# A change to a kernel

A Trainium2 kernel in raw Bass. Each change is traced through the code before it is run; then its result is given, and at the end why.

## The inputs

From the reference program:

~~~python
D_MODEL = 1024
BATCH = 1
SEQ = 256
DEPTH = 2
HEAD_DIM = 64
RMS_EPS = 1e-6
ROPE_THETA = 10000.0
Q_BLOCK = 128
N_BRANCHES = 3
BRANCH_WIDTH = 512
SSM_WIDTH = BRANCH_WIDTH
SSM_GROUP = 16
SSM_GROUPS = SSM_WIDTH // SSM_GROUP
SSM_STATE = 64
DT_MIN = 0.001
DT_MAX = 0.1
NSA_HEADS = 8
NSA_KV_HEADS = 2
NSA_GROUP = NSA_HEADS // NSA_KV_HEADS
NSA_WIDTH = NSA_HEADS * HEAD_DIM
NSA_KV_COLS = 3 * 2 * NSA_KV_HEADS * HEAD_DIM
NSA_GATE_COLS = 3 * NSA_HEADS
CMP_LEN = 32
CMP_STRIDE = 16
CMP_HIDDEN = 128
SEL_LEN = 64
SEL_TOPK = 16
WINDOW = 512
FORCE_BONUS = 1e6
SB_HEADS = 8
SB_WIDTH = SB_HEADS * HEAD_DIM
D_FF = 2816
CONV_WIDTH = 3
IN_WIDTH = SSM_WIDTH + NSA_WIDTH + NSA_KV_COLS + NSA_GATE_COLS + 3 * SB_WIDTH + N_BRANCHES * D_MODEL
kernel_name = "hybrid_s5_nsa_stickbreak_gated_merge"
~~~

The reference program's inputs, by name, type and shape:

~~~text
x: float32 [1, 256, 1024]
norm_mix: float32 [2, 1024]
w_in: float32 [2, 1024, 6424]
ssm_lam_re: float32 [2, 32, 64]
ssm_lam_im: float32 [2, 32, 64]
ssm_log_step: float32 [2, 32]
ssm_b_re: float32 [2, 32, 64, 16]
ssm_b_im: float32 [2, 32, 64, 16]
ssm_c_re: float32 [2, 32, 16, 64]
ssm_c_im: float32 [2, 32, 16, 64]
ssm_d: float32 [2, 32, 16]
ssm_w_glu: float32 [2, 512, 512]
cmp_w1_k: float32 [2, 32, 64, 128]
cmp_w2_k: float32 [2, 128, 64]
cmp_pos_k: float32 [2, 32, 64]
cmp_w1_v: float32 [2, 32, 64, 128]
cmp_w2_v: float32 [2, 128, 64]
cmp_pos_v: float32 [2, 32, 64]
w_branch: float32 [2, 3, 512, 1024]
w_out: float32 [2, 1024, 1024]
norm_ffn: float32 [2, 1024]
ffn_w_up: float32 [2, 1024, 5632]
ffn_conv_w: float32 [2, 3, 5632]
ffn_conv_b: float32 [2, 5632]
ffn_w_down: float32 [2, 2816, 1024]
norm_final: float32 [1024]
~~~

## The kernel

This version passes the check below. Parts that the changes do not touch are left out, as marked.

~~~python
from contextlib import ExitStack
import concourse.bass as bass
from concourse import mybir
F32 = mybir.dt.float32
F32R = mybir.dt.float32r
ALU = mybir.AluOpType
ACT = mybir.ActivationFunctionType
AX = mybir.AxisListType.X
P = 128
D = 1024
T = 256
DEPTH = 2
KD = D // P
NT = T // P
EPS = 1e-6
HD = 64
SCALE = HD ** -0.5
HEADS = 8
CH = 512
JC = CH // P
GROUPS, STATES, GCH = 32, 64, 16
ST = GROUPS * STATES // P
CMP, CSTR = 32, 16
NC = (T - CMP) // CSTR + 1
L2 = CMP // 2
F = 2816
FT = F // P
STEPS = F // (2 * P)
NEG = -1e30
TWO_PI = 6.283185307179586
PI_HIGH = 6.28125
PI_MID = int((TWO_PI - PI_HIGH) * 2 ** 21) / 2 ** 21
PI_PARTS = (PI_HIGH, PI_MID, TWO_PI - PI_HIGH - PI_MID)
MAGIC = 1.5 * 2 ** 23
C_U, C_Q, C_KV = 0, 512, 1024
C_G = 1792
C_SQ, C_SK, C_SV = 1816, 2328, 2840
C_M = 3352
RING = 3
SLOT = 2048
VG = 2 * P + 3 * HEADS
PLAN = ([("vg", k) for k in range(2)]
# ... lines 43 to 49 left out
C_FFN = len(PLAN)
CHUNKS = C_FFN + 3 * STEPS
assert CHUNKS % RING == 0
SIDES = [2, 2, 1, 1, 1, 1]
I_U, I_FILL = 6, 8
I_Y = I_FILL + 18
I_OUT = I_Y + 6
LOOP = 4
assert 3 + 2 * LOOP == STEPS
PIECE = SLOT // 2
SPLIT = 3
BY_ROW = ({i for i, p in enumerate(PLAN) if p[0] in ("vg", "wide", "branch", "out")}
          | {C_FFN + 4 + 3 * c for c in range(STEPS - 1)} | {CHUNKS - 1})
PIECES = [(i, e) for i in range(CHUNKS) for e in range(2)]
PIECE_OF = {at: s for s, at in reversed(list(enumerate(PIECES)))}
S_U, S_FILL, S_Y, S_OUT, S_FFN = (PIECE_OF[(i, 0)] for i in (I_U, I_FILL, I_Y, I_OUT, C_FFN))
S_K, S_Q = 4, 8
assert len(PIECES) % SPLIT == 0 and S_Y == S_FILL + 36 and S_OUT == S_Y + 12
TURN = 12
FILL = ([("sbq", 0), ("sbq", 1), ("sbk", 0), ("sbk", 1), ("sbv", 0), ("sbv", 1)]
        + [("gate", b, i) for b in (1, 2, 0) for i in range(4)]
        + [("y", 1, i) for i in range(4)] + [("glu", 0), ("glu", 1)] + [("y", 2, i) for i in range(4)])
U_VG, U_K, U_Q, U_U, U_FILL = 0, 2, 4, 6, 8
U_GLU = U_FILL + 22
U_Y = U_FILL + len(FILL)
U_OUT = U_Y + 4
U_FFN = U_OUT + 4
UNITS = U_FFN + 2 * STEPS
assert UNITS % 2 == 0
def ffn_piece(c, n=0):
    return S_FFN + 2 * n + (4 + 6 * (c - 1) if c else 0)
SLOTS = 2 * len(FILL)
NSA = 16
CMP_HID, CMP_OUT, CMP_S, CMP_T = 0, 2, 3, 6
PAIRS = NSA // 2
ROUNDS = [m for m in range(PAIRS) for _ in range(1 + m % 2)]
NSA_S = {5 + (5 * m) // 2: m for m in range(PAIRS)}
NSA_X = {s + 1: m for s, m in NSA_S.items()}
NSA_R = {s + 2: m for s, m in NSA_S.items()}
NSA_T = {s + 3 + e: 3 * (m // 2) + m % 2 + e for s, m in NSA_S.items() for e in range(1 + m % 2)}
NSA_C = {s + 1: r for s, r in NSA_T.items()}
NSA_V = {s + (4 if 0 < m and m % 2 == 0 else 5): m for s, m in NSA_S.items()}
SB_Z = {s: k for k, s in enumerate((25, 29, 34, 39))}
SB_A = {s + 1: k for s, k in SB_Z.items()}
SB_P = {s + 2: k for s, k in SB_Z.items()}
SB_R = {s + 3 + (k == 2): k for s, k in SB_Z.items()}
SB_M = {s + 1: k for s, k in SB_R.items()}
SB_O = {s + 2: k for s, k in SB_R.items()}
SB_D = {s - (k == 0): k for s, k in SB_M.items()}
# ... lines 99 to 102 left out
TABLE = {0: (4, 10, 5, 6), 1: (4, 10, 6, 7), 2: (10, ST, 5, 6), 3: (10, ST, 6, 7)}
OS_SPLIT = {47: 0, 49: 1}
GELU, ON_SPLIT, OB_SPLIT = 42, 34, 46
SPLIT_AT = {q: S_FILL + 2 + q for q in range(1, 37)} | {(32 if j < 7 else 36) + 2 * j: S_Y + j for j in range(3, 10)}
K_ID, K_ROT, K_TRI, K_NEG1 = 0, 128, 256, 384
K_COS, K_SIN = 512, 768
K_MASK = 1024
K_CMASK = 1280
K_PAR = 1312
K_NPAR = 1314
K_HALF = 1316
K_SUM = 1318
K_ALL = 1350
A_D, A_PK, A_PV, A_PKS = 16, 64, 80, 112
L_RE, L_IM, L_ST = 0, 32, 64
B_W0, B_W1, B_PVS = 0, 22 * 2, 96
C_W2, C_B = 0, 44
def constants():
# ... lines 121 to 135 left out
    k[:, K_COS:K_COS + T] = np.tile(cs, (4, 1))
    k[:, K_SIN:K_SIN + T] = np.tile(sn, (4, 1))
# ... lines 138 to 147 left out
def kind_of(i):
    return PLAN[i][0] if i < C_FFN else "ffn"
class Tally:
    def __init__(self, sem, name, per_round, start=0, rounds=DEPTH):
        self.sem, self.name, self.per_round, self.start, self.made = sem, name, per_round, start, 0
        self.total = per_round * rounds
    def up(self, n=1):
        self.made += n
        return n
    def last(self):
        return self.start + self.made
    def at(self, r, k):
        return r * self.per_round + (self.start + k)
def build(nc, x, norm_mix, w_in, ssm_lam_re, ssm_lam_im, ssm_log_step, ssm_b_re, ssm_b_im,
# ... lines 162 to 164 left out
    with ExitStack() as ctx:
        def sb(name, shape, dtype=F32):
            return ctx.enter_context(nc.sbuf_tensor(name, shape, dtype))
        def bank(name):
            return ctx.enter_context(nc.psum_tensor(name, [P, 512], F32))
        tallies = []
        def sem(name, per_round=0, start=0, rounds=DEPTH):
            t = Tally(ctx.enter_context(nc.semaphore(name)), name, per_round, start, rounds)
            tallies.append(t)
            return t
        ring = sb("ring", [P, RING, SLOT])
        kon = sb("kon", [P, K_ALL])
        xr = sb("xr", [P, NT, D])
        hh = sb("hh", [P, KD, T], F32R)
        hl = sb("hl", [P, KD, T], F32R)
# ... lines 180 to 183 left out
        mr = sb("mr", [P, NT, D])
        rstd = sb("rstd", [P, NT])
        ssum = sb("ssum", [P, NT, 2])
        sbias = sb("sbias", [P, NT])
# ... lines 188 to 196 left out
        qr = sb("qr", [P, 4, T])
        kr = sb("kr", [P, 4, T])
        vn = sb("vn", [P, NT, 2, P])
        ng = sb("ng", [P, NT, 3 * HEADS])
# ... lines 201 to 219 left out
        BL = sb("BL", [P, 2, JC, P])
        CL = sb("CL", [P, 2, JC, P])
        s5a = sb("s5a", [P, 2, 2 * T])
        s5x = sb("s5x", [P, 2, T])
        s5i = sb("s5i", [P, 4])
        ends = sb("ends", [P, ST, 4])
        s5h = sb("s5h", [P, 4, 2, T])
        work = sb("work", [P, 3, 2, 2 * T])
        pr = work[:, 0:2]
        pT = work[:, 2]
        sbw = [work[:, e] for e in range(2)]
        sbp = kr[:, :, :].rearrange("p (h b) t -> p h (b t)", h=2)
        s5as = [s5a[:, :, :], *(mr[:, n, :].rearrange("p (c t) -> p c t", c=2) for n in range(2)),
                *(s5h[:, 2 * n:2 * n + 2].rearrange("p n c t -> p n (c t)") for n in range(2)),
                st[:, :, :].rearrange("p (c t) q -> p c (t q)", c=2)]
        s5xs = [s5x[:, :, :], bnat[:, :, :, :].rearrange("p c t i -> p c (t i)")]
        cv = work[:, 0]
        aT = work[:, 1]
        yt = work[:, 2]
        cS = work[:, 2, 0, 0:NSA * NC].rearrange("p (n c) -> p n c", c=NC)
        cP = cE[:, :, 0:NC]
        rt = work[:, 0, 0, :]
        blk = s5a[:, :, :].rearrange("p a b -> p (a b)").rearrange("p (r g n a) -> p r g n a", r=2, g=2, a=L2)
        hp = work[:, 1, 0, :].rearrange("p (r e) -> p r e", r=4)
        bb = s5h[:, 2, :, :].rearrange("p c (t i) -> p c t i", i=GCH)
        bbt = s5h[:, 3, :, :].rearrange("p c (t i) -> p c t i", i=GCH)
        CN = cnat[:, :, :, :].rearrange("p c j q -> p (c j q)").rearrange("p (j q) -> p j q", j=JC)
        bx = gate[:, 0:4, :].rearrange("p a b -> p (a b)").rearrange("p (c t i) -> p c t i", c=2, t=ST)
        cx = gate[:, 4:8, :].rearrange("p a b -> p (a b)").rearrange("p (c j q) -> p c j q", c=2, j=JC)
        tmp_d = [gate[:, 8 + 4 * c:12 + 4 * c, :].rearrange("p a b -> p (a b)").rearrange("p (t n) -> p t n", t=ST)
                 for c in range(2)]
        tmp_p = [s5h[:, 2 * c:2 * c + 2].rearrange("p a b t -> p (a b t)").rearrange("p (t n) -> p t n", t=ST)
                 for c in range(2)]
        gates = gate[:, :, :].rearrange("p a b -> p (a b)").rearrange("p (n t d) -> p n t d", n=3, t=NT)
        xn = gates[:, 2]
        g_next, g_ffn = gates[:, 1, 0], gates[:, 1, 1]
        glu_w = tab[:, 0].rearrange("p t c -> p (t c)").rearrange("p (k n) -> p k n", k=JC)
        def cmp_w(r):
            return (mr, xn)[r].rearrange("p a b -> p (a b)").rearrange("p (a e) -> p a e", e=P)
        pj = [bank(f"pj{i}") for i in range(2)]
        bX = [bank(f"bX{i}") for i in range(2)]
        bY = bank("bY")
        bA = bank("bA")
        bB = bank("bB")
        bO = bank("bO")
        across_banks = [bX[0], bX[1], bA, bB]
        ident_in = sem("ident_in")
        consts_in = sem("consts_in")
        x_in = [sem(f"x_in{i}") for i in range(NT)]
        g_in = [sem(f"g_in{i}", 16, 16 if i else 0) for i in range(2)]
        setup = sem("setup")
        passed = sem("passed")
        out_sent = sem("out_sent")
        landed = [sem(f"landed{i}", 16 * CHUNKS // RING) for i in range(RING)]
        pair_in = [sem(f"pair_in{i}", 16 * n) for i, n in enumerate(SIDES)]
        w_hi = sem("w_hi", len(PIECES))
        w_lo = sem("w_lo", len(PIECES), 6)
        w_used = sem("w_used", len(PIECES), SPLIT)
        cmp_in = [sem(f"cmp_in{i}", 32) for i in range(2)]
        glu_in = sem("glu_in", 16)
        upper_in = [sem(f"upper_in{i}", 16) for i in range(2)]
        lam_in = sem("lam_in")
        lam_turned = sem("lam_turned")
        lam_ready = sem("lam_ready")
        rows_in = sem("rows_in", 16 * 11)
# ... lines 285 to 368 left out
        down_done = sem("down_done", 4)
        ident = kon[:, K_ID:K_ID + P]
        def chunk_at(l, i):
            return landed[i % RING].at(l, 16 * (i // RING + 1))
# ... lines 373 to 406 left out
        def unit(n):
            return pj[n % 2][:, :].rearrange("p (m t) -> p m t", m=2)
        def slot_of(i):
            return ring[:, i % RING, :]
        def nsa_pair(m):
            return m // 2, m % 2, P * (m % 2 + 1)
        xd = x.rearrange("b (t p) d -> p (b t) d", p=P)
        od = out.rearrange("b (t p) d -> p (b t) d", p=P)
        def half(h):
            return slice(CH * h, CH * h + CH)
        def order(n, t, h):
            return 1 + (2 * h + t if n % 2 else 2 * t + h)
        def turned_bank(t, h):
            return across_banks[2 * t + h][:, :].rearrange("p (k c) -> p k c", k=JC)
        def turned(buf, t, k):
            return buf[:, k:k + JC, P * t:P * t + P]
        def of_layers(ap):
            return ap.rearrange("p (l r) -> p l r", l=DEPTH)
        step, lrs, th, mag, sn, sh, kk, t1, red, cs, ar, ai, den, rden, nr, fr, fi, t2 = (s5p[:, n, :] for n in range(18))
        def tiles_of(ap, l):
            return ap[:, ST * l:ST * l + ST]
        def w3(ap):
            return ap.rearrange("p (t o) -> p t o", o=1).broadcast_to([P, ST, GCH])
        block = ctx.enter_context(nc.Block())
        @block.sync
        def _(sp):
            sp.dma_start(xr[:, 0, :], xd[:, 0, :]).then_inc(x_in[0].sem, 16)
            sp.wait_ge(setup.sem, 1)
            sp.sem_inc(passed.sem, 1)
            sp.dma_start(stP[L_RE:L_RE + DEPTH * ST, :], ssm_lam_re.rearrange("l (t w) p -> (l t) (w p)", w=2))\
                .then_inc(lam_in.sem, 16)
            sp.dma_start(stP[L_IM:L_IM + DEPTH * ST, :], ssm_lam_im.rearrange("l (t w) p -> (l t) (w p)", w=2))\
                .then_inc(lam_in.sem, 16)
            for l in range(DEPTH):
                sp.dma_start(lstep[L_ST + 32 * l:L_ST + 32 * l + ST, :],
                             ssm_log_step[l:l + 1].rearrange("l (t w) -> (l t) w", w=2)).then_inc(lam_in.sem, 16)
            sp.dma_start(kon[:, K_ID:K_ID + P], consts[:, K_ID:K_ID + P]).then_inc(ident_in.sem, 16)
            sp.dma_start(g_next, norm_mix[0:1, :].broadcast_to([P, D])).then_inc(g_in[1].sem, 16)
            sp.dma_start(xr[:, 1, :], xd[:, 1, :]).then_inc(x_in[1].sem, 16)
            def row(w, l):
                return w[bass.ds(l, 1)]
            def par_in(dst, src):
                sp.dma_start(dst, src).then_inc(rows_in.sem, rows_in.up(16))
            def mat_in(dst, src):
                sp.dma_start(dst, src).then_inc(mats_in.sem, mats_in.up(16))
            def chunk_split(i):
                return PIECE_OF[(i, 1)] + 1
            def load(l, i):
                kind, *at = PLAN[i]
                dst = slot_of(i)
                k = chunk_split((i - RING) % CHUNKS)
                sp.wait_ge(w_lo.sem, w_lo.at(l, k if i >= RING else k - len(PIECES)))
                sp.sem_inc(passed.sem, 1)
                if kind == "in":
# ... lines 461 to 480 left out
                else:
                    b, h = at
                    dst = dst.rearrange("p (k n) -> p k n", k=JC)
                    w = row(w_branch, l)[:, b, :, half(h)]
                    if b == 1:
                        src = w.rearrange("l (s k p) n -> s p (l k) n", p=HD, s=2)
# ... lines 487 to 491 left out
            def load_cmp(l, r):
                src = row((cmp_w1_k, cmp_w1_v)[r], l).rearrange("l (a b) d e -> (b d) (l a) e", b=2)
                dst = cmp_w(r)
                for a in range(0, L2, L2 // 2):
                    sp.dma_start(dst[:, a:a + L2 // 2], src[:, a:a + L2 // 2])\
                        .then_inc(cmp_in[r].sem, cmp_in[r].up(16))
# ... lines 498 to 527 left out
            def load_mats(l):
                for r, w in enumerate((ssm_b_re, ssm_b_im)):
                    mat_in(bnat[:, r], row(w, l).rearrange("l (t w) p i -> (w p) (l t) i", w=2))
                for r, w in enumerate((ssm_c_re, ssm_c_im)):
                    mat_in(cnat[:, r], row(w, l).rearrange("l (j q) i p -> (q i) (l j) p", j=JC))
                for r, w in enumerate((cmp_w2_k, cmp_w2_v)):
                    mat_in(w2[:, r], row(w, l).rearrange("l e d -> (l e) d"))
            for l in range(DEPTH):
# ... lines 536 to 538 left out
                if l == 0:
                    sp.dma_start(kon[:, P:K_ALL], consts[:, P:K_ALL]).then_inc(consts_in.sem, 16)
                load(l, 3)
                if l == 0:
# ... lines 543 to 547 left out
                for i in range(5, C_FFN):
# ... lines 549 to 555 left out
                    if i == I_Y + 4:
# ... lines 557 to 559 left out
                        sp.dma_start(g_ffn, row(norm_ffn, l).broadcast_to([P, D]))\
                            .then_inc(g_in[0].sem, g_in[0].up(16))
                        after = norm_mix[l + 1:l + 2, :] if l < DEPTH - 1 else norm_final.rearrange("(o d) -> o d", o=1)
                        sp.dma_start(g_next, after.broadcast_to([P, D])).then_inc(g_in[1].sem, g_in[1].up(16))
                    if i == I_Y + 2:
                        sp.wait_ge(h5_ready.sem, h5_ready.at(l, ST))
# ... lines 566 to 589 left out
            for t in range(NT):
                for h in range(2):
                    sp.wait_ge(xn_ready.sem, xn_ready.at(n, 2 * t + h + 1))
                    sp.sem_inc(passed.sem, 1)
                    sp.dma_start(od[:, t, half(h)], xn[:, t, half(h)]).then_inc(out_sent.sem, 16)
            sp.wait_ge(out_sent.sem, 64)
        @block.tensor
        def _(pe):
            def mm(o, a, b, start, stop):
                return nc.tensor.matmul(o, a, b, start=start, stop=stop, skip_group_check=True)
            def tiles(n, lhs, rhs, kt, halves=(0, 1)):
                for m in halves:
                    for k in range(kt):
                        ins = mm(pj[n % 2][:, T * m:T * m + T], lhs(m, k), rhs(k), k == 0, k == kt - 1)
                if 1 in halves:
                    ins.then_inc(unit_done.sem, unit_done.up())
            def piece(l, s, o, turn=0):
                pe.wait_ge(w_lo.sem, w_lo.at(l, s + 1) + turn)
                hi, lo = (w[:, s % SPLIT, :].rearrange("p (k n) -> p k n", k=KD) for w in (wh, wl))
                for k in range(KD):
                    if s == S_FFN and k % JC == 0:
                        pe.wait_ge(h_ready.sem, h_ready.at(l, 11 + k // JC))
                    mm(o, hi[:, k, :], hh[:, k, :], k == 0, False)
                    mm(o, hi[:, k, :], hl[:, k, :], False, False)
                    ins = mm(o, lo[:, k, :], hh[:, k, :], False, k == KD - 1)
                return ins
            def across(l, s, t, o, first, n, start, stop):
                hi, lo = (w[:, s % SPLIT, 0:2 * n].rearrange("p (k n) -> p k n", k=2) for w in (wh, wl))
                c = slice(P * t, P * t + P)
                for k in range(2):
                    mm(o, hl[:, first + k, c], hi[:, k, :], start and k == 0, False)
                    mm(o, hh[:, first + k, c], lo[:, k, :], False, False)
                    ins = mm(o, hh[:, first + k, c], hi[:, k, :], False, stop and k == 1)
                return ins
            def wide(l, s, r, n, first, at=None):
                pe.wait_ge(w_lo.sem, w_lo.at(l, s + 1))
                for t in range(NT):
                    if r == 0:
                        pe.wait_ge(unit_out[t].sem, unit_out[t].at(l, n // 2))
                    if at:
                        pe.wait_ge(h_ready.sem, h_ready.at(l, at[t]))
                    ins = across(l, s, t, pj[t][:, :], first, CH, r == 0, r == 3)
                    if r == 3 and t == 0:
                        ins.then_inc(wide_done.sem, wide_done.up())
                ins.then_inc(w_used.sem, w_used.up())
            def branch_rows(l, s, e, t, n, first):
                if t == 0:
                    pe.wait_ge(w_lo.sem, w_lo.at(l, s + 1))
                if e == 0:
                    pe.wait_ge(unit_out[t].sem, unit_out[t].at(l, n // 2))
                ins = across(l, s, t, pj[t][:, :], first + 2 * e, CH, e == 0, e == 1)
                if t:
                    ins.then_inc(w_used.sem, w_used.up())
                elif e:
                    ins.then_inc(wide_done.sem, wide_done.up())
            def turn(src, t, h):
                for k in range(JC):
                    ins = nc.tensor.transpose(turned_bank(t, h)[:, k, :], src[:, t, CH * h + P * k:CH * h + P * k + P],
                                              ident)
                ins.then_inc(h_turned.sem, h_turned.up())
            def turn_normed(n, t):
                for h in range(2):
                    pe.wait_ge(xn_ready.sem, xn_ready.at(n, 2 * t + h + 1))
                    turn(xn, t, h)
            def turn_merged(l, t, h):
                pe.wait_ge(m_ready.sem, m_ready.at(l, 5 + 2 * h + t))
                turn(mr, t, h)
            def idle(n):
                for _ in range(n):
                    mm(bY[:, 0:P], ident, ident, True, True)
            pe.wait_ge(ident_in.sem, 16)
            idle(10)
            for l in range(DEPTH):
                turn_normed(2 * l, 0)
                if l == 0:
                    pe.wait_ge(step_row.sem, 2)
                    nc.tensor.transpose(bO[:, 0:P], stP, ident).then_inc(lam_turned.sem, 1)
                    idle(4)
                    turn_normed(2 * l, 1)
                idle(4)
                for t in range(NT):
                    pe.wait_ge(unit_out[t].sem, unit_out[t].at(l, 0))
                def vg(s, t):
                    pe.wait_ge(w_lo.sem, w_lo.at(l, s + 1))
                    pe.wait_ge(h_ready.sem, h_ready.at(l, 2 * t + s // 2 + 1))
                    ins = across(l, s, t, pj[t][:, 0:VG], 2 * s, VG, s == 0, s == 3)
                    if t:
                        ins.then_inc(w_used.sem, w_used.up())
                    elif s == 3:
                        ins.then_inc(wide_done.sem, wide_done.up())
# ... lines 680 to 688 left out
                def narrow(n):
                    pe.wait_ge(unit_out[n % 2].sem, unit_out[n % 2].at(l, n // 2))
                    for m in range(2):
                        piece(l, 2 * n + m, pj[n % 2][:, T * m:T * m + T]).then_inc(w_used.sem, w_used.up())
                def rotate(o, src, u):
                    pe.wait_ge(unit_out[u % 2].sem, unit_out[u % 2].at(l, u // 2 + 1))
                    src = src.rearrange("p a b -> p (a b)")
                    mm(o[:, 0:src.shape[1]], kon[:, K_ROT:K_ROT + P], src, True, True)\
                        .then_inc(rot_done.sem, rot_done.up())
                for n in range(U_K, U_U):
                    narrow(n)
                    if n == U_Q:
                        pe.wait_ge(rows_in.sem, rows_in.at(l, 16 * 11))
                        for m, part in enumerate((stA, stB, stC)):
                            nc.tensor.transpose(bY[:, P * m:P * m + P], part, ident)\
                                .then_inc(par_turned.sem, par_turned.up())
                if l == 0:
                    pe.wait_ge(consts_in.sem, 16)
                    pe.wait_ge(lam_ready.sem, 1)
                    pe.wait_ge(step_exp.sem, 1)
                rotate(bO, kr[:, 0:2, :], U_K)
                rotate(bX[1], kr[:, 2:3, :], U_K + 1)
                narrow(U_U)
                rotate(bA, qr[:, 0:2, :], U_Q)
                rotate(bB, qr[:, 2:4, :], U_Q + 1)
                narrow(U_U + 1)
                def filler(q):
# ... lines 716 to 737 left out
                    else:
                        if odd == 0:
                            pe.wait_ge(unit_out[n % 2].sem, unit_out[n % 2].at(l, n // 2))
                        piece(l, S_FILL + q, pj[n % 2][:, T * odd:T * odd + T]).then_inc(w_used.sem, w_used.up())
                def cmp_hidden(r):
                    if r == 0:
                        pe.wait_ge(rot_ready.sem, rot_ready.at(l, 4))
                    pe.wait_ge(cmp_in[r].sem, cmp_in[r].at(l, 32))
                    w = cmp_w(r)
                    pe.wait_ge(blk_ready.sem, blk_ready.at(l, r + 1))
                    for a in range(L2):
                        c = 32 * (a % 4)
                        ins = nc.tensor.matmul((bA, bB)[r][c:c + 32, 0:P],
                                               blk[:, r, :, :, a].rearrange("p g n -> p (g n)"), w[:, a, :],
                                               start=a < 4, stop=a >= L2 - 4, skip_group_check=True, tile_position=(0, c))
                    ins.then_inc(hq_done.sem, hq_done.up())
                def cmp_sum(r):
                    pe.wait_ge(hq_out.sem, hq_out.at(l, r + 1))
                    mm((bA, bB)[r][:, P:P + 32], hp[:, r, :], kon[:, K_SUM:K_SUM + 32], True, True)\
                        .then_inc(hid_done.sem, hid_done.up())
# ... lines 758 to 770 left out
                def cmp_scores():
                    pe.wait_ge(kc_ready.sem, kc_ready.at(l, 1))
                    for i in range(4):
                        for t in range(NT):
                            c = 16 * (NT * i + t)
                            for s in range(2):
                                ins = mm((bA, bO)[s][:, c:c + NC], qr[HD * s:HD * s + HD, i, P * t:P * t + P],
                                         kc[HD * s:HD * s + HD, 0:NC], True, True)
                    ins.then_inc(cs_done.sem, cs_done.up())
                def cmp_turn():
                    pe.wait_ge(cp_ready.sem, cp_ready.at(l, 1))
                    for i in range(4):
                        ins = nc.tensor.transpose(bO[:, P * i:P * i + P],
                                                  cE[:, 4 * i:4 * i + 4, :].rearrange("p a b -> p (a b)"), ident)
                    ins.then_inc(pc_done.sem, pc_done.up())
# ... lines 786 to 799 left out
                def nsa_scores(m):
                    i, t, w = nsa_pair(m)
                    if m == 0:
                        pe.wait_ge(cs_ready.sem, cs_ready.at(l, 1))
                        pe.wait_ge(kc_ready.sem, kc_ready.at(l, 2))
                    else:
                        pe.wait_ge(s_max.sem, s_max.at(l, m))
                    for s in range(2):
                        rows = slice(HD * s, HD * s + HD)
                        ins = mm((bA, bB)[s][:, 0:2 * w], qr[rows, i, P * t:P * t + P], kr[rows, 1:3, 0:w], True, True)
                    ins.then_inc(s_done.sem, s_done.up())
                def nsa_turn(r):
                    m = ROUNDS[r]
                    pe.wait_ge(s_prob.sem, s_prob.at(l, m + 1))
                    if r == 0:
                        pe.wait_ge(pc_ready.sem, pc_ready.at(l, 1))
                    else:
                        pe.wait_ge(t_ready.sem, t_ready.at(l, r))
                    for n in range(4):
                        s, c = (ROUNDS[r - 1] == m, n) if m % 2 else (n // 2, n % 2)
                        ins = nc.tensor.transpose(bO[:, P * n:P * n + P], pr[:, m % 2, int(s), P * c:P * c + P], ident)
                    ins.then_inc(t_done.sem, t_done.up())
                in_y = {"y": 0, "o": 0}
                def y_bank_free():
                    if in_y["y"]:
                        pe.wait_ge(y_used.sem, y_used.at(l, in_y["y"]))
                    if in_y["o"]:
                        pe.wait_ge(on_ready.sem, on_ready.at(l, in_y["o"]))
# ... lines 828 to 857 left out
                def sb_rest(k):
                    pe.wait_ge(z_spm.sem, z_spm.at(l, k + 1))
                    tri, neg1 = kon[:, K_TRI:K_TRI + P], kon[:, K_NEG1:K_NEG1 + P]
                    for e in range(2):
                        z, p = (bA, bB)[e], sbp[:, e, :]
                        mm(z[:, 0:T], tri, p[:, 0:T], False, False)
                        mm(z[:, P:T], neg1, p[:, T:T + P], False, False)
                        ins = mm(z[:, T:T + P], tri, p[:, T:T + P], False, True)
                    ins.then_inc(r_done.sem, r_done.up())
# ... lines 867 to 892 left out
                def s5_outputs(j):
                    pe.wait_ge(h5_ready.sem, h5_ready.at(l, 4 * j + 4))
                    y_bank_free()
                    for k, (w, n, h) in enumerate(((CL[:, 0], 0, 0), (CN, 1, 1), (CL[:, 1], 1, 0), (CL[:, 1], 0, 1))):
                        for e in range(4):
                            r = 32 * e
                            ins = nc.tensor.matmul(bY[r:r + 32, 0:T], w[:, j, r:r + 32],
                                                   s5as[(4 * j + e) % 6][:, n, T * h:T * h + T], start=k == 0, stop=k == 3,
                                                   skip_group_check=True, tile_position=(0, r))
                    ins.then_inc(y_done.sem, y_done.up())
                    in_y["y"] += 1
# ... lines 904 to 964 left out
                def up(s, n, turn=0, times=1):
                    pe.wait_ge(unit_out[n % 2].sem, unit_out[n % 2].at(l, n // 2) + turn * 2)
                    for m in range(2):
                        piece(l, s + m, pj[n % 2][:, T * m:T * m + T], turn * TURN)\
                            .then_inc(w_used.sem, 1)
                        w_used.made += times
                def down(s, k, t, h, start, stop):
                    o, c = across_banks[2 * t + h][:, :], slice(T * k + P * t, T * k + P * t + P)
                    hi, lo = (w[:, (s + k) % SPLIT, half(h)] for w in (wh, wl))
                    mm(o, al[:, c], hi, start, False)
                    mm(o, ah[:, c], lo, False, False)
                    return mm(o, ah[:, c], hi, False, stop)
                def dn(s, c, turn=0, times=1):
                    pe.wait_ge(a_split.sem, a_split.at(l, c + 1) + turn * 2)
                    for k in range(2):
                        pe.wait_ge(w_lo.sem, w_lo.at(l, s + k + 1) + turn * TURN)
                        for t in range(NT):
                            for h in range(2):
                                ins = down(s, k, t, h, times == 1 and c == 0 and k == 0, False)
                        ins.then_inc(w_used.sem, 1)
                        w_used.made += times
                def ffn_step(cc, turn=0, times=1):
                    up(ffn_piece(cc), U_FFN + 2 * cc, turn, times)
                    up(ffn_piece(cc, 1), U_FFN + 2 * cc + 1, turn, times)
                    if cc:
                        dn(ffn_piece(cc, 2), cc - 1, turn, times)
# ... lines 991 to 1013 left out
        def _(a):
            A = nc.scalar.activation
            def square(n, t, h):
                if n:
                    a.wait_ge(x_ready.sem, x_ready.at(n, order(n, t, h)))
                else:
                    a.wait_ge(x_in[t].sem, 16)
                A(xn[:, t, half(h)], xr[:, t, half(h)], ACT.Square, accum_out=ssum[:, t, h:h + 1])\
                    .then_inc(sq_done.sem, sq_done.up())
            def root(n, t):
                a.wait_ge(bias_ready.sem, bias_ready.at(n, t + 1))
                a.wait_ge(sq_done.sem, sq_done.at(n, order(n, t, 1)))
                A(rstd[:, t:t + 1], ssum[:, t, 1:2], ACT.Sqrt, bias=sbias[:, t:t + 1], scale=1.0 / D)\
                    .then_inc(root_ready.sem, root_ready.up())
            def turned_hi(l, n, t, h, k):
                a.wait_ge(h_turned.sem, h_turned.at(l, n))
                A(turned(hh, t, k), turned_bank(t, h), ACT.Copy).then_inc(h_hi.sem, h_hi.up())
            def load_root():
                A(one[:, 0:1], one[:, 1:2], ACT.Sqrt)
            def copy_out(l, n, dst, func=ACT.Copy, scale=1.0):
                t, k = summed(n)
                a.wait_ge(t.sem, t.at(l, k))
                src = unit(n) if len(dst.shape) == 3 else pj[n % 2][:, :]
                A(dst, src, func, scale=scale).then_inc(unit_out[n % 2].sem, unit_out[n % 2].up())
            def split_hi(l, s, turn=0, times=1):
                i = PIECES[s][0]
                a.wait_ge(landed[i % RING].sem, chunk_at(l, i) + turn * 32)
                if kind_of(i) == "branch" and i < I_Y + 2:
                    a.wait_ge(upper_in[i - I_Y].sem, upper_in[i - I_Y].at(l, 16))
                if i < len(SIDES):
                    a.wait_ge(pair_in[i].sem, pair_in[i].at(l, 16 * SIDES[i]))
                a.wait_ge(w_used.sem, w_used.at(l, s + 1 - SPLIT) + turn * TURN)
                src, dst = piece_from(s, wh)
                A(dst, src, ACT.Copy).then_inc(w_hi.sem, 1)
                w_hi.made += times
            a.wait_ge(setup.sem, 5)
            for l in range(DEPTH):
# ... lines 1051 to 1071 left out
                if l == 0:
                    split_hi(l, 1)
                    split_hi(l, 2)
                    a.wait_ge(lam_turned.sem, 1)
                    A(lam, bO[:, 0:L_ST], ACT.Copy).then_inc(lam_ready.sem, 1)
                    A(of_layers(step), bO[:, L_ST:P].rearrange("p (l r) -> p l r", l=DEPTH)[:, :, 0:ST], ACT.Exp)\
                        .then_inc(step_exp.sem, 1)
# ... lines 1079 to 1086 left out
                for t in range(NT):
                    w, k = summed(U_VG + t)
                    a.wait_ge(w.sem, w.at(l, k))
                    A(vn[:, t, :, :].rearrange("p b c -> p (b c)"), pj[t][:, 0:2 * P], ACT.Copy)
                    A(ng[:, t, :], pj[t][:, 2 * P:VG], ACT.Copy).then_inc(unit_out[t].sem, unit_out[t].up())
                    split_hi(l, 5 + t)
                for t in range(NT):
# ... lines 1094 to 1104 left out
                def branch_hi(dst, src):
                    A(hh[:, dst, :], src, ACT.Copy).then_inc(b_hi.sem, b_hi.up())
                for q in range(SLOTS):
# ... lines 1108 to 1110 left out
                    if q - 1 in NSA_V and NSA_V[q - 1] % 2:
                        m = NSA_V[q - 1]
                        a.wait_ge(v_done.sem, v_done.at(l, m + 1))
                        A(oN[:, m // 2, :], bY[:, T:2 * T], ACT.Copy).then_inc(on_ready.sem, on_ready.up())
                    if q in NSA_C:
                        r = NSA_C[q]
                        m = ROUNDS[r]
                        a.wait_ge(t_done.sem, t_done.at(l, r + 1))
                        if m:
                            a.wait_ge(v_done.sem, v_done.at(l, m))
                        A(pT[:, r % 3 // 2, :], bO[:, :], ACT.Copy).then_inc(t_ready.sem, t_ready.up())
                    if q in NSA_X:
                        m = NSA_X[q]
# ... lines 1124 to 1204 left out
                    if q == CMP_OUT:
                        a.wait_ge(kc_done.sem, kc_done.at(l, 1))
                        A(kc[:, 0:NC], bO[:, 0:NC], ACT.Copy).then_inc(kc_ready.sem, kc_ready.up())
                        a.wait_ge(kc_done.sem, kc_done.at(l, 2))
                        for r in range(0, P, 32):
# ... lines 1210 to 1252 left out
                def conv(n, e, tile, turn=0, times=1):
                    t, k = summed(n)
                    a.wait_ge(t.sem, t.at(l, k) + turn * TURN)
                    for m in range(2):
                        ins = A(cv[:, e, T * m:T * m + T], pj[n % 2][:, T * m:T * m + T], ACT.Identity,
                                bias=par[:, 2, bass.ds(tile + (C_B + m), 1)],
                                scale=par[:, 2, bass.ds(tile + (C_W2 + m), 1)])
                    ins.then_inc(cv_last.sem, 1)
                    cv_last.made += times
# ... lines 1262 to 1290 left out
                ffn_step(0, 0)
                ffn_step(1, 1)
                with a.Fori(0, LOOP) as j:
                    ffn_step(j * 2 + 2, 2, j, LOOP)
                    ffn_step(j * 2 + 3, 3, j, LOOP)
                ffn_step(STEPS - 1, STEPS - 1)
            load_root()
            n = 2 * DEPTH
            for t in range(NT):
                square(n, t, 0)
                square(n, t, 1)
                root(n, t)
        @block.vector
        def _(v):
            TT, TS, STT = nc.vector.tensor_tensor, nc.vector.tensor_scalar, nc.vector.scalar_tensor_tensor
            for part in (stP, stA, stB, stC):
                nc.vector.memset(part, 0.0).then_inc(setup.sem, 1)
            nc.vector.memset(one[:, :], 1.0).then_inc(setup.sem, 1)
            nc.vector.memset(cE[:, :, :], 0.0)
            nc.vector.memset(vc[:, :, :], 0.0)
            v.sem_inc(w_lo.sem, w_lo.start)
            v.sem_inc(w_used.sem, w_used.start)
            v.sem_inc(params_free.sem, 1)
            v.sem_inc(unit_out[0].sem, 1)
            v.sem_inc(unit_out[1].sem, 1)
            v.sem_inc(a_split.sem, a_split.start)
            def split_lo(l, s, turn=0, times=1):
                v.wait_ge(w_hi.sem, w_hi.at(l, s + 1) + turn * TURN)
                src, dst = piece_from(s, wl)
                hi = piece_from(s, wh)[1]
                TT(dst, src, hi.bitcast(F32), ALU.subtract).then_inc(w_lo.sem, 1)
                w_lo.made += times
            def norm_bias(n, t):
                v.wait_ge(sq_done.sem, sq_done.at(n, order(n, t, 0)))
                TS(sbias[:, t:t + 1], ssum[:, t, 0:1], 1.0 / D, EPS, ALU.mult, ALU.add)\
                    .then_inc(bias_ready.sem, bias_ready.up())
            def norm_rows(n, t):
                v.wait_ge(root_ready.sem, root_ready.at(n, t + 1))
                nc.vector.reciprocal(rstd[:, t:t + 1], rstd[:, t:t + 1]).then_inc(dve_step.sem, dve_step.up())
                v.wait_ge(dve_step.sem, dve_step.last())
                g, gain = (g_in[0], g_ffn) if n % 2 else (g_in[1], g_next)
                v.wait_ge(g.sem, g.at(n // 2, 16) if n % 2 else g.at(n // 2, 0))
                for h in range(2):
                    STT(xn[:, t, half(h)], xr[:, t, half(h)], rstd[:, t:t + 1], gain[:, half(h)], ALU.mult, ALU.mult)\
                        .then_inc(xn_ready.sem, xn_ready.up())
            def turned_lo(l, n, t, h, k):
                v.wait_ge(h_hi.sem, h_hi.at(l, n))
                TT(turned(hl, t, k), turned_bank(t, h), turned(hh, t, k).bitcast(F32), ALU.subtract)\
                    .then_inc(h_ready.sem, h_ready.up())
            def x_down(l, t, h):
                v.wait_ge(down_done.sem, down_done.at(l, 2 * t + h + 1))
                xq = xr[:, t, half(h)]
                TT(xq, xq, across_banks[2 * t + h][:, :], ALU.add).then_inc(x_ready.sem, x_ready.up())
            def x_out(l, t, h):
                n = U_OUT + 2 * h + t
                w, k = summed(n)
                v.wait_ge(w.sem, w.at(l, k))
                xq = xr[:, t, half(h)]
                STT(xq, pj[t][:, :], 0.5, xq, ALU.mult, ALU.add).then_inc(unit_out[t].sem, unit_out[t].up())
                v.wait_ge(unit_out[t].sem, unit_out[t].at(l, n // 2 + 1))
                v.sem_inc(x_ready.sem, x_ready.up())
            def gate_unit(b, i):
                return U_FILL + FILL.index(("gate", b, i))
            def merge(l, n, b, q):
# ... lines 1355 to 1359 left out
                if b == 1:
                    dst = mr[:, t, half(h)]
                else:
                    k = q if b == 2 else 4 + q
                    if k >= 2:
                        v.wait_ge(m_ready.sem, m_ready.at(l, k - 1))
                    dst = yt[:, k % 2, :]
                STT(dst, gates[:, b, t, half(h)], 1.0, pj[t][:, :], ALU.add, ALU.mult)\
                    .then_inc(unit_out[n % 2].sem, unit_out[n % 2].up())
            def stepped(ins):
                ins.then_inc(dve_step.sem, dve_step.up())
                v.wait_ge(dve_step.sem, dve_step.last())
            def angles():
# ... lines 1373 to 1380 left out
                for part in PI_PARTS:
                    stepped(STT(red, kk, -part, src, ALU.mult, ALU.add))
                    src = red
                TS(red, red, 3.1415925, -3.1415925, ALU.min, ALU.max).then_inc(ang_ready.sem, 1)
            def turns():
# ... lines 1386 to 1389 left out
                stepped(TS(cs, cs, -2.0, 1.0, ALU.mult, ALU.add))
                nc.vector.tensor_copy(tab[:, 0, :, 0], tiles_of(cs, 0))
                nc.vector.tensor_copy(tab[:, 1, :, 0], tiles_of(sn, 0))
                TT(ar, mag, cs, ALU.mult)
                TT(ai, mag, sn, ALU.mult)
# ... lines 1395 to 1436 left out
            for l in range(DEPTH):
# ... lines 1438 to 1532 left out
                def branch_lo(dst, src):
                    v.wait_ge(b_hi.sem, b_split.last() + 1)
                    TT(hl[:, dst, :], src, hh[:, dst, :].bitcast(F32), ALU.subtract)\
                        .then_inc(b_split.sem, b_split.up())
# ... lines 1537 to 1539 left out
                def cmp_softmax():
                    v.wait_ge(cs_done.sem, cs_done.at(l, 1))
                    def per_key(n):
                        return cm[:, n, :].rearrange("p (n o) -> p n o", o=1).broadcast_to([P, NSA, NC])
# ... lines 1544 to 1549 left out
                    v.wait_ge(dve_step.sem, dve_step.last())
                    nc.vector.tensor_reduce(cm[:, 0, :], cS, AX, ALU.max).then_inc(dve_step.sem, dve_step.up())
                    v.wait_ge(dve_step.sem, dve_step.last())
                    TS(cm[:, 0, :], cm[:, 0, :], 0.1 * NEG, None, ALU.max).then_inc(dve_step.sem, dve_step.up())
                    v.wait_ge(dve_step.sem, dve_step.last())
                    TT(cS, cS, per_key(0), ALU.subtract).then_inc(cs_ready.sem, cs_ready.up())
                    v.wait_ge(ce_ready.sem, ce_ready.at(l, 1))
                    nc.vector.tensor_reduce(cm[:, 1, :], cP, AX, ALU.add).then_inc(dve_step.sem, dve_step.up())
                    v.wait_ge(dve_step.sem, dve_step.last())
                    TS(cm[:, 1, :], cm[:, 1, :], 1e-30, None, ALU.max).then_inc(dve_step.sem, dve_step.up())
                    v.wait_ge(dve_step.sem, dve_step.last())
                    nc.vector.reciprocal(cm[:, 1, :], cm[:, 1, :]).then_inc(dve_step.sem, dve_step.up())
                    v.wait_ge(dve_step.sem, dve_step.last())
                    g0 = ng[:, :, :].rearrange("p t (s i b) -> p i s t b", s=2, b=3)
# ... lines 1564 to 1582 left out
                def nsa_sum(m):
                    i, t, w = nsa_pair(m)
                    v.wait_ge(s_exp.sem, s_exp.at(l, m + 1))
                    if m >= 2:
                        v.wait_ge(s_prob.sem, s_prob.at(l, m - 1))
                    g = ginv[:, t, :].rearrange("p (s i b) -> p s i b", s=2, b=3)[:, :, i, 1:3]
                    stepped(STT(rc[:, m % 2, :].rearrange("p (s b) -> p s b", s=2),
                                sm[:, m % 2, :].rearrange("p (s b) -> p s b", s=2), 1e-30, g, ALU.max, ALU.mult))
                    nc.vector.reciprocal(rg[:, m % 2, :], rc[:, m % 2, :]).then_inc(s_rec.sem, s_rec.up())
                def halves(ap, m=4):
                    return ap.rearrange("p (m t) -> p m t", m=m)
                def s5_turn(s):
                    v.wait_ge(x5_done.sem, x5_done.at(l, s // 2 + 1))
                    if s >= 6:
                        v.wait_ge(y_done.sem, y_done.at(l, (s - 6) // 4 + 1))
                    for c in range(2):
                        ins = TT(halves(s5as[s % 6][:, c, :]), halves(bX[s % 2][:, :]),
                                 tab[:, c, s:s + 1, :].broadcast_to([P, 4, P]), ALU.mult)
                    ins.then_inc(x5_used.sem, x5_used.up())
# ... lines 1602 to 1617 left out
                def table_ends():
                    for n, (src, sign) in enumerate(((0, 1.0), (1, 1.0), (1, -1.0), (0, 1.0))):
                        ins = TS(ends[:, :, n], tab[:, src, :, P - 1], sign, None, ALU.mult)
                    stepped(ins)
# ... lines 1622 to 1624 left out
                for q in range(SLOTS):
                    f = q // 2
                    if q - 1 in S5_Y:
                        j = S5_Y[q - 1]
                        v.wait_ge(y_done.sem, y_done.at(l, j + 1))
                        STT(yT[:, j, :], uT[:, j, :], par[:, 0, A_D + j:A_D + j + 1],
                            bY[:, 0:T], ALU.mult, ALU.add).then_inc(y_used.sem, y_used.up())
                    if q - 1 in SB_O:
                        k = SB_O[q - 1]
                        v.wait_ge(o_done.sem, o_done.at(l, k + 1))
                        nc.vector.tensor_copy(oB[:, k, :], bO[:, 0:T]).then_inc(ob_ready.sem, ob_ready.up())
                    if q in NSA_X:
                        nsa_max(NSA_X[q])
# ... lines 1638 to 1766 left out
        def _(g):
            TT = nc.gpsimd.tensor_tensor
            def stepped(ins):
                ins.then_inc(pool_step.sem, pool_step.up())
                g.wait_ge(pool_step.sem, pool_step.last())
            def spread_c(l):
                g.wait_ge(mats_in.sem, mats_in.at(l, 16 * 6))
                if l == 0:
                    g.wait_ge(consts_in.sem, 16)
                for c, mask in enumerate((K_PAR, K_NPAR)):
                    for w in range(2):
                        m = kon[:, mask + w:mask + w + 1].rearrange("p (a b) -> p a b", a=1)
                        ins = TT(cx[:, c, :, STATES * w:STATES * w + STATES], cnat[:, c],
                                 m.broadcast_to([P, JC, STATES]), ALU.mult)
                    ins.then_inc(cx_ready.sem, cx_ready.up())
# ... lines 1782 to 1821 left out
                def add_merged(k, n):
                    g.wait_ge(unit_out[n % 2].sem, unit_out[n % 2].at(l, n // 2 + 1))
                    if k >= 4:
                        g.wait_ge(m_ready.sem, m_ready.at(l, k - 3))
                    m = mr[:, k % 2, half(k % 4 // 2)]
                    TT(m, m, yt[:, k % 2, :], ALU.add)\
                        .then_inc(m_ready.sem, m_ready.up())
                def s5_turn(s):
                    g.wait_ge(x5_used.sem, x5_used.at(l, s + 1))
                    if s >= 2:
                        g.wait_ge(h5_ready.sem, h5_ready.at(l, s - 1))
                    c, n = s5as[s % 6][:, 0, :], s5as[s % 6][:, 1, :]
                    x = s5xs[s % 2]
                    TT(x[:, 0, :], c[:, 0:T], n[:, T:2 * T], ALU.add)
                    TT(x[:, 1, :], c[:, T:2 * T], n[:, 0:T], ALU.subtract).then_inc(x5_turned.sem, x5_turned.up())
                def s5_back(s):
                    g.wait_ge(g5_ready.sem, g5_ready.at(l, s + 1))
                    gs = s5xs[s % 2].rearrange("p c (b t) -> p (c b) t", b=2)
                    for c in range(2):
                        ins = TT(s5as[s % 6][:, c, :].rearrange("p (m t) -> p m t", m=4), gs,
                                 tab[:, c, s:s + 1, :].broadcast_to([P, 4, P]), ALU.mult)
                    ins.then_inc(h5_ready.sem, h5_ready.up())
                def diagonal(ap):
                    d = ap.rearrange("p h (b t) -> p (h b) t", b=2)[:, :, 0:P]
                    g.sem_inc(passed.sem, 1)
                    return nc.gpsimd.affine_select(out=d, in_=d, pattern=[[0, 4], [1, P]], compare_op=ALU.is_gt,
                                                   fill=0.0, base=0, channel_multiplier=-1)
# ... lines 1849 to 1867 left out
                def product(cc, turn=0, times=1):
                    n = U_FFN + 2 * cc + 1
                    g.wait_ge(sg_ready.sem, sg_ready.at(l, cc + 1) + turn * 2)
                    g.wait_ge(unit_out[n % 2].sem, unit_out[n % 2].at(l, n // 2 + 1) + turn * 2)
                    g.wait_ge(a_split.sem, a_split.at(l, cc - 1) + turn * 2)
                    TT(aT[:, cc % 2, :], cv[:, 0, :], cv[:, 1, :], ALU.mult).then_inc(a_ready.sem, 1)
                    a_ready.made += times
# ... lines 1875 to 1895 left out
def kernel(**inputs):
# ... lines 1897 to 1905 left out
    for name in names + ["consts"]:
        a = constants() if name == "consts" else np.ascontiguousarray(inputs[name])
        arrays[f"in_{name}"] = a
        args.append(nc.dram_tensor(f"in_{name}", a.shape, mybir.dt.from_np(a.dtype), kind="ExternalInput").ap())
    args.append(nc.dram_tensor("out", (1, T, D), F32, kind="ExternalOutput").ap())
# ... lines 1911 to 1914 left out
~~~

## The check

Each version is built for the chip and then run in the instruction-level simulator with its race detector on. The run must end, and the outputs must be finite and agree with the reference within bounds. A version can fail by a data race, a semaphore race, a deadlock, NaN or inf, wrong values, a read of memory that it has not written, or a refusal by the build. The simulator fills memory that was never written with NaN and refuses most reads of bytes that still belong to an earlier tile.

## Change 1, to the kernel above

~~~diff
--- before.py
+++ after.py
@@ -233,6 +233,7 @@
                 *(s5h[:, 2 * n:2 * n + 2].rearrange("p n c t -> p n (c t)") for n in range(2)),
                 st[:, :, :].rearrange("p (c t) q -> p c (t q)", c=2)]
         s5xs = [s5x[:, :, :], bnat[:, :, :, :].rearrange("p c t i -> p c (t i)")]
+        ones_row = kr[0:1, 0, 0:P]
         cv = work[:, 0]
         aT = work[:, 1]
         yt = work[:, 2]
@@ -263,10 +264,14 @@
         bB = bank("bB")
         bO = bank("bO")
         across_banks = [bX[0], bX[1], bA, bB]
+        first_gain = [bY[:, :], pj[1][:, :]]
         ident_in = sem("ident_in")
+        g_row = sem("g_row")
+        ones_set = sem("ones_set")
+        g_spread = sem("g_spread")
         consts_in = sem("consts_in")
         x_in = [sem(f"x_in{i}") for i in range(NT)]
-        g_in = [sem(f"g_in{i}", 16, 16 if i else 0) for i in range(2)]
+        g_in = [sem(f"g_in{i}", 16) for i in range(2)]
         setup = sem("setup")
         passed = sem("passed")
         out_sent = sem("out_sent")
@@ -431,6 +436,9 @@
         @block.sync
         def _(sp):
             sp.dma_start(xr[:, 0, :], xd[:, 0, :]).then_inc(x_in[0].sem, 16)
+            sp.dma_start(kon[:, K_ID:K_ID + P], consts[:, K_ID:K_ID + P]).then_inc(ident_in.sem, 16)
+            sp.dma_start(g_next[0:1, :], norm_mix[0:1, :]).then_inc(g_row.sem, 16)
+            sp.dma_start(xr[:, 1, :], xd[:, 1, :]).then_inc(x_in[1].sem, 16)
             sp.wait_ge(setup.sem, 1)
             sp.sem_inc(passed.sem, 1)
             sp.dma_start(stP[L_RE:L_RE + DEPTH * ST, :], ssm_lam_re.rearrange("l (t w) p -> (l t) (w p)", w=2))\
@@ -440,9 +448,6 @@
             for l in range(DEPTH):
                 sp.dma_start(lstep[L_ST + 32 * l:L_ST + 32 * l + ST, :],
                              ssm_log_step[l:l + 1].rearrange("l (t w) -> (l t) w", w=2)).then_inc(lam_in.sem, 16)
-            sp.dma_start(kon[:, K_ID:K_ID + P], consts[:, K_ID:K_ID + P]).then_inc(ident_in.sem, 16)
-            sp.dma_start(g_next, norm_mix[0:1, :].broadcast_to([P, D])).then_inc(g_in[1].sem, 16)
-            sp.dma_start(xr[:, 1, :], xd[:, 1, :]).then_inc(x_in[1].sem, 16)
             def row(w, l):
                 return w[bass.ds(l, 1)]
             def par_in(dst, src):
@@ -656,9 +661,13 @@
                 turn(mr, t, h)
             def idle(n):
                 for _ in range(n):
-                    mm(bY[:, 0:P], ident, ident, True, True)
+                    mm(bO[:, 2 * P:3 * P], ident, ident, True, True)
             pe.wait_ge(ident_in.sem, 16)
             idle(10)
+            pe.wait_ge(ones_set.sem, 1)
+            pe.wait_ge(g_row.sem, 16)
+            for h in range(2):
+                mm(first_gain[h], ones_row, g_next[0:1, half(h)], True, True).then_inc(g_spread.sem, 1)
             for l in range(DEPTH):
                 turn_normed(2 * l, 0)
                 if l == 0:
@@ -1303,6 +1312,7 @@
         @block.vector
         def _(v):
             TT, TS, STT = nc.vector.tensor_tensor, nc.vector.tensor_scalar, nc.vector.scalar_tensor_tensor
+            nc.vector.memset(ones_row, 1.0).then_inc(ones_set.sem, 1)
             for part in (stP, stA, stB, stC):
                 nc.vector.memset(part, 0.0).then_inc(setup.sem, 1)
             nc.vector.memset(one[:, :], 1.0).then_inc(setup.sem, 1)
@@ -1329,9 +1339,13 @@
                 nc.vector.reciprocal(rstd[:, t:t + 1], rstd[:, t:t + 1]).then_inc(dve_step.sem, dve_step.up())
                 v.wait_ge(dve_step.sem, dve_step.last())
                 g, gain = (g_in[0], g_ffn) if n % 2 else (g_in[1], g_next)
-                v.wait_ge(g.sem, g.at(n // 2, 16) if n % 2 else g.at(n // 2, 0))
+                if n:
+                    v.wait_ge(g.sem, g.at(n // 2, 16 if n % 2 else 0))
                 for h in range(2):
-                    STT(xn[:, t, half(h)], xr[:, t, half(h)], rstd[:, t:t + 1], gain[:, half(h)], ALU.mult, ALU.mult)\
+                    if n == 0:
+                        v.wait_ge(g_spread.sem, h + 1)
+                    STT(xn[:, t, half(h)], xr[:, t, half(h)], rstd[:, t:t + 1], gain[:, half(h)] if n else first_gain[h],
+                        ALU.mult, ALU.mult)\
                         .then_inc(xn_ready.sem, xn_ready.up())
             def turned_lo(l, n, t, h, k):
                 v.wait_ge(h_hi.sem, h_hi.at(l, n))
~~~

### Trace

1. The diff in order.
 - `ones_row = kr[0:1, 0, 0:P]` names one partition, 128 floats of `kr`.
 - `first_gain` names `bY` and `pj[1]`. New semaphores: `g_row`, `ones_set`, `g_spread`.
 - `g_in[1]` loses its start of 16.
 - SP issues the identity, one row of gain and `xr[:, 1, :]` before `sp.wait_ge(setup.sem, 1)`. The three later DMAs, the broadcast among them, go.
 - `idle` writes `bO[:, 2 * P:3 * P]` instead of `bY[:, 0:P]`.
 - PE adds two matmuls into `first_gain`, after `ones_set` and `g_row`.
 - DVE adds a memset of `ones_row`.
 - `norm_rows` waits on `g_in` only for n > 0, and reads `first_gain[h]` for n = 0.

2. Do the `g_in[1]` counts still meet? With start 0, `at(r, k)` is 16r + k. The remaining increments are one of 16 per layer, the `g_next` load of `after`. For n = 2 the wait is `at(1, 0)` = 16, met by layer 0's load; for n = 4 it is `at(2, 0)` = 32, met by layer 1's. For odd n, `g_in[0]` gives 16 and then 32, as before. Made equals 32 equals total. The counts agree.

3. Who writes the operands of the new matmuls? `nc.vector.memset(ones_row, 1.0)` increments `ones_set` to 1 and PE waits for 1. The row DMA into `g_next[0:1, :]` brings `g_row` to 16 and PE waits for 16. Partitions 1 to 127 of `g_next` stay unwritten at n = 0, but the new STT reads `first_gain[h]` in their place. Operand shapes are lhsT [1, 128], rhs [1, 512], output [128, 512] fp32: exactly one 2 KiB bank, with K = 1 at start partition 0. Product is 1.0 times the gain on every partition. Each matmul has start and stop set, so it overwrites. The operands are legal and written.

4. Are `kr` or `g_next` overwritten too early? `kr` first receives the K units, which come from PE matmuls issued after the gain matmuls; the Trainium skill's TensorE page states that matmuls complete in program order, so a completion from a later one covers the read of `ones_row`. `g_next` lies at floats 2048 to 3071 of `gate`, which is also `gate[:, 8:12]`, `tmp_d[0]`. The table lines that write it are partly left out. DVE's norm follows `g_spread`, hence the PE reads; the order of the unseen writers is not guessed at.

5. Does `norm_rows` for n = 0 have a safe PSUM read? For t = 0, h = 0 it waits `g_spread >= 1` and reads `bY`; at h = 1 it waits for 2 and reads `pj[1]`. While `bY` is read, PE writes `pj[1]`, a different bank. With t = 1 both waits already hold. The STT has one SBUF tensor, one PSUM tensor and an SBUF pointer scalar, so only one tensor input is in PSUM. 

6. When is `pj[1]` next written? `vg(s, 1)` first waits `h_ready.at(l, 2 * t + s // 2 + 1)`, which is 3 for s = 0. That third count needs `turn(xn, 1, 0)`, which waits `xn_ready` 3, and then a DVE `turned_lo`. The DVE calls that place `norm_rows(0, 1)` against `turned_lo` are left out. If that call runs both halves ahead of the third `turned_lo`, the read at h = 1 precedes it on a FIFO queue. `bY` is next written by the parameter transposes after `narrow(U_Q)`, far behind the same `h_ready` counts. No printed line opens a fault here, and the moved `idle` no longer touches `bY`.

7. Deadlock at the start? PE needs `ident_in`, `ones_set`, `g_row`; the two DMAs are issued with no wait in front, and the memset is the first DVE instruction. DVE then needs `g_spread`, which needs only those. `turn_normed(0, 0)` comes after the gain matmuls. No cycle.

8. Where does `bO` have other users while `idle` runs? `idle(10)` runs before anything else has touched `bO`. At l = 0, after `turn_normed(0, 0)`, PE executes:
 - `nc.tensor.transpose(bO[:, 0:P], stP, ident).then_inc(lam_turned.sem, 1)`,
 - `idle(4)`, four matmuls, now into `bO[:, 256:384]`,
 - `turn_normed(2 * l, 1)`, then `idle(4)` again.

 ACT, after `split_hi(l, 1)` and `split_hi(l, 2)`, does `a.wait_ge(lam_turned.sem, 1)`, then `A(lam, bO[:, 0:L_ST], ACT.Copy)` with `lam_ready`, then an Exp of `bO[:, L_ST:P]` with `step_exp`.

9. Does anything order those idle matmuls against the two ACT reads? The wait on `lam_turned` is met by the transpose alone, so it does not order ACT after the `idle(4)` writes. In the other direction, PE waits for `lam_ready` and `step_exp` only before `rotate(bO, ...)`, after the narrow units. Between lie only `xn_ready` waits for the second tile, which are produced by DVE and not by these ACT reads. The second `idle(4)` can therefore meet either read. The three SBUF waits inside `split_hi` can delay ACT, but a delay is not an order.

10. Do disjoint columns excuse it? Columns 256 to 383 against 0 to 127 share no bytes, but floats 0 to 511 are one 2 KiB bank and both accesses span all quadrants. The Trainium skill's PSUM page says that a TensorE write and a ScalarE read in the same bank and quadrant collide whichever columns they use, and that such pairs need a semaphore per bank. The kernel's own `y_bank_free` waits for readers of both halves of `bY`, in keeping with that rule. Formerly `idle` wrote `bY`, which nobody read at this point, so the transposed lambda bank was left quiet until `rotate`.

11. Does the layer 1 `idle(4)` matter? It follows `turn_normed(2, 0)`, which needs the updated `xr` of layer 0, downstream of the `bO` copies there. That one closes. `has_written` bits cleared by `idle`'s start flag touch no open group, since the lambda transpose is a single write.

12. Weighing: counts, operands, values and start-up order hold. The unordered pair in step 9 exists on every schedule as a missing edge, whether or not the times actually overlap. The forecast is a bank conflict in `bO` between PE's `idle(4)` and ACT's reads of the turned lambda rows, reported as a data race. The remaining doubt is whether the detector counts whole banks or only bytes.

Verdict before the run: it fails with a data race (chance of passing: 20 in 100).

### Result

The version failed with a data race.

~~~text
PsumBankConflict: PSUM bank conflict (core 0): Activation READ(bO) and the earlier PE WRITE(bO) both use PSUM bank 7, partitions 0-31, and nothing orders them: the earlier instruction is PE instruction #37 and engine Activation is only synchronized with PE instructions through #33.
Prior Instruction I-631 :  PE Matmult out=[dt.float32@bO_set+256:[[512, 128], [1, 128]]] in=[dt.float32@kon_set:[[1350, 128], [1, 128]], dt.float32@kon_set:[[1350, 128], [1, 128]]] start_tensor_calc=True stop_tensor_calc=True tile_size=(128, 128) tile_position=(0, 0) 
Current Instruction I-5684 : ACT Activation wait:S[lam_turned]>=1 out=[dt.float32@hid_set:[[64, 128], [1, 64]]] in=[dt.float32@bO_set:[[512, 128], [1, 64]], 0, 1, 0] func=ActivationFunctionType.Copy  update:S[lam_ready]++1
~~~

## Trying a fix

Step 9 of the trace found this fault. The prior write, PE instruction #37 at `bO_set+256`, comes from `idle`; ACT's copy of `bO` waits only for `lam_turned` and is synchronized with PE through #33. The repair must give `idle`, the gain and the lambda rows separate banks. Restoring `idle` to `bY` requires moving the first gain half to `pj[0]`.

~~~diff
--- before.py
+++ after.py
@@ -265,5 +265,5 @@
         bO = bank("bO")
         across_banks = [bX[0], bX[1], bA, bB]
-        first_gain = [bY[:, :], pj[1][:, :]]
+        first_gain = [pj[0][:, :], pj[1][:, :]]
         ident_in = sem("ident_in")
         g_row = sem("g_row")
@@ -662,5 +662,5 @@
             def idle(n):
                 for _ in range(n):
-                    mm(bO[:, 2 * P:3 * P], ident, ident, True, True)
+                    mm(bY[:, 0:P], ident, ident, True, True)
             pe.wait_ge(ident_in.sem, 16)
             idle(10)
~~~

At start-up `idle` has `bY` to itself and `bO` is left alone after the lambda transpose. The new risk is `vg(0, 0)` overwriting the gain in `pj[0]`. At l = 0 PE first runs `turn_normed(0, 1)`, whose last wait is `xn_ready` at 4, so all four gain reads have finished before either `pj` bank is rewritten. No semaphore count or space changes. A small doubt remains about left-out writers of `gate` and `kr`. Chance of passing: 89 in 100.

The patched version passed the check.

The run confirms that the two edits together pass; neither was tested alone, and the patched version was not run on a chip. It cures the fault, with no added wait, and gives up nothing of the change's aim. Two claims in the cause are too strong. "must give" is false, since semaphores could also order `bO`. "requires moving the first gain half to `pj[0]`" is false too: that half must leave `bY` or be ordered there, but `pj[0]` is one choice.

## Why change 1 failed

The deciding rule is that of the Trainium skill's PSUM page, and the checker applies it: accesses of two engines must be ordered per bank and quadrant, whatever columns they use.

Before the change `idle` wrote `bY`, which held no gain, and no printed PE line touched `bO` between the lambda transpose and `rotate` (a few lines there are left out), where the waits on `lam_ready` and `step_exp` cover both ACT reads.

A chip would be harmed if the accesses overlap (not run): the skill page gives `PSUM_COLLISION`, status 1004 and wrong data for a TensorE write against a ScalarE read, disjoint columns included.

The trace in hindsight. The forecast was right. Steps 8 to 10 decided it: the post of `lam_turned` precedes `idle(4)`, and the bank is shared.

Step 9 is false in "Between lie only `xn_ready` waits": before `rotate`, PE also waits on `unit_out`, `w_lo`, `h_ready` and `rows_in`. None of these lies between the transpose and the second `idle(4)`, so the finding stands. The second `idle(4)` is the one that meets the reads: PE instruction #37 is its last matmul, and ACT is synchronized with PE only through #33.

Step 6 leaned on left-out DVE order; the printed `turn_normed(2 * l, 1)` closes it by waiting for `xn_ready` 4. Step 4 left the `tmp_d[0]` writers open; the patched version keeps the matmul's read of `g_next` and passed.

Step 12's doubt is settled: the checker goes by bank and partitions, not only by the bytes.

To carry over. When dummy or warm-up matmuls are moved to another PSUM bank, list every access that another engine makes to the same quadrants of that bank, and check that each is ordered either before or after the dummy writes, whatever columns they use. A semaphore posted before the dummy writes does not order a later reader after them.
